# A change to a kernel

A Trainium2 kernel in raw Bass. Each change is traced through the code before it is run; then its result is given, and at the end why.

## The inputs

From the reference program:

~~~python
D_MODEL = 1024
BATCH = 1
SEQ = 128
DEPTH = 2
DEC_BATCH = 1
DEC_SEQ = 512
PAST_LEN = 128
GRID_W = 64
ROPE_BASE = 10000.0
NORM_EPS = 1e-6
NEG_INF = -1e30
QBLOCK = 128
N_BRANCH = 4
BRANCH_W = 256
RET_H = 4
RET_DK = 64
RET_DV = 64
RET_CHUNK = 128
WIN_HQ = 4
WIN_HKV = 2
WIN_HD = 64
WINDOW = 128
WIN_BLOCK = 128
DIFF_H = 4
DIFF_D = 32
DIFF_DV = 2 * DIFF_D
MLA_H = 4
MLA_NOPE = 64
MLA_ROPE = 32
MLA_V = 64
MLA_QRANK = 256
MLA_KVRANK = 128
D_FF = 2816
CONV_W = 3
IN_SPLITS = (RET_H * RET_DK, RET_H * RET_DK, RET_H * RET_DV, RET_H * RET_DV, WIN_HQ * WIN_HD, WIN_HKV * WIN_HD, WIN_HKV * WIN_HD, DIFF_H * 2 * DIFF_D, DIFF_H * 2 * DIFF_D, DIFF_H * DIFF_DV, MLA_QRANK, MLA_KVRANK, MLA_ROPE)
IN_WIDTH = sum(IN_SPLITS)
kernel_name = 'hybrid_diffusion_step'
~~~

The reference program's inputs, by name, type and shape:

~~~text
x_prompt: float32 [1, 128, 1024]
x_sample: float32 [1, 512, 1024]
state_ret: float32 [1, 2, 2, 4, 64, 64]
cache_win_k: float32 [1, 2, 128, 2, 64]
cache_win_v: float32 [1, 2, 128, 2, 64]
cache_diff_k: float32 [1, 2, 128, 4, 64]
cache_diff_v: float32 [1, 2, 128, 4, 64]
cache_mla_ckv: float32 [1, 2, 128, 128]
cache_mla_krope: float32 [1, 2, 128, 32]
c: float32 [1, 1024]
c_ctx: float32 [1024]
w_mod: float32 [2, 1024, 6144]
b_mod: float32 [2, 6144]
g_mix: float32 [2, 1024]
w_in: float32 [2, 1024, 2720]
ret_decay: float32 [2, 2, 4]
win_sink: float32 [2, 4]
diff_lambda: float32 [2, 4, 32]
g_diff: float32 [2, 64]
g_mla_q: float32 [2, 256]
w_mla_uq: float32 [2, 256, 384]
g_mla_kv: float32 [2, 128]
w_mla_ukv: float32 [2, 128, 512]
w_branch: float32 [2, 4, 256, 1024]
w_gate: float32 [2, 1024, 4096]
b_gate: float32 [2, 4096]
w_out: float32 [2, 1024, 1024]
g_ffn: float32 [2, 1024]
w_up: float32 [2, 1024, 5632]
b_up: float32 [2, 5632]
w_conv: float32 [2, 3, 5632]
b_conv: float32 [2, 5632]
w_down: float32 [2, 2816, 1024]
g_final: float32 [1024]
~~~

## The kernel

This version passes the check below. Parts that the changes do not touch are left out, as marked.

~~~python
import math
from contextlib import ExitStack
import numpy as np
import concourse.bass as bass
from concourse import mybir
F32 = mybir.dt.float32
F32R = mybir.dt.float32r
ACT = mybir.ActivationFunctionType
ALU = mybir.AluOpType
AX = mybir.AxisListType
P = 128
D = 1024
KD = D // P
# ... lines 14 to 16 left out
TOK = CTX + LAT
T = TOK // P
NL = LAT // P
HALF = TOK // 2
# ... lines 21 to 27 left out
BW = 256
# ... lines 29 to 31 left out
BANK = 512
# ... lines 33 to 36 left out
G_COLS = [(0, 512), (512, 512), (1024, 512), (1536, 512), (2304, 336), (2048, 336)]
# ... lines 38 to 56 left out
    at, where = 0, {}
# ... lines 58 to 89 left out
MOD_ORDER = [i for p in range(4) for i in (p, p + 4)] + list(range(8, 24))
PAIR_AT = {(g, dh, kh): 4 * g + 2 * dh + kh for g in range(2) for dh in range(2) for kh in range(2)}
def weight_units(li):
    mod = iter(MOD_ORDER[8 if li else 0:])
# ... lines 94 to 104 left out
    for kind, i in MLP:
# ... lines 106 to 110 left out
TURN_BANK = {"in": ((2, 3), (1, 4), (3, 5), (6, 7), (4, 5)), "ffn": ((2, 3), (0, 1), (4, 5), (2, 3), (6, 7))}
# ... lines 112 to 121 left out
RAW = 3
WS = 2
EARLY_HOME = {("mod", 1): RAW, ("mod", 5): RAW + 1, ("mod", 3): RAW + 2, ("mod", 7): RAW + 3}
def unit_homes():
    homes, ring = [], 0
    for kind, i, _, li in UNITS:
# ... lines 128 to 133 left out
HOME = unit_homes()
SPLIT_KEYS = [(kind, i) for kind, i, split, _ in LAYER_UNITS[0] if split]
assert SPLIT_KEYS == [(kind, i) for kind, i, split, _ in LAYER_UNITS[1] if split]
N_SPLIT = len(SPLIT_KEYS)
# ... lines 138 to 156 left out
    kind, i, _, li = UNITS[u]
    return 2 if kind == "up" or kind == "in" and i[0] == 5 or first_block(kind, i, li) is not None else 1
def loaded_count(u):
    return 16 * sum(unit_loads(v) for v in range(u + 1) if HOME[v] == HOME[u])
# ... lines 161 to 171 left out
def fill_order(br):
    n, at = br - 1, (8, 14, 18)[br - 1]
    gate = lambda c: ("gate", 16 * n + c)
    branch = lambda c: ("branch", 16 * n + c)
    mod, row = (lambda k: ("mod", at + k)), (lambda k: ("mod_row", at + k))
# ... lines 177 to 220 left out
def build(nc, a, outs):
# ... lines 222 to 224 left out
    with ctx:
        slab = nc.alloc_sbuf_tensor("slab", [P, (nc.sbuf_usable_end - 1344) // 4], F32)
        top = [1536]
        def at(name, shape, dtype=F32, offset=None):
            size = int(np.prod(shape[1:])) * 4
            if offset is None:
                offset = top[0]
                top[0] += (size + 31) // 32 * 32
            assert offset + size <= nc.sbuf_usable_end - 64, (name, offset + size)
            return nc.alloc_sbuf_tensor_at(name, shape, dtype, offset=offset)
# ... lines 235 to 237 left out
        h_hi, h_lo = at("h_hi", [P, KD, TOK], F32R), at("h_lo", [P, KD, TOK], F32R)
# ... lines 239 to 244 left out
        vcol = at("vcol", [P, 317])
        mcol = at("mcol", [P, 64])
        cond = at("cond", [P, 16])
        cond_c = at("cond_c", [P, KD, 34])
        mod = at("mod", [P, 48, 2])
# ... lines 250 to 269 left out
        BASE = (top[0] + 511) // 512 * 512
        Z0, Z1, TMP, PR, PTR, OR, FM, OTR = (BASE + b for b in (0, 10240, 20480, 26624, 36864, 41984, 47104, 69632))
# ... lines 272 to 282 left out
        probs = at("probs", [P, 4, TOK], offset=PR)
        probs_x = at("probs_x", [P, 2, TOK], offset=FM + 15488)
        probs_t = at("probs_t", [P, 2, T, P], offset=PTR)
        probs_u = {br: at(f"probs_u{br}", [P, 2, T, P], offset=o) for br, o in ((1, FM + 11264), (2, Z0), (3, Z1))}
# ... lines 287 to 292 left out
        sq_kv = at("sq_kv", [P, T, P], offset=PTR)
# ... lines 294 to 300 stand in the diff
        state_c = at("state_c", [P, 4, 64], offset=PR + 8192)
        wq_t, wk_t = at("wq_t", [P, 2, TOK], offset=FM), at("wk_t", [P, 2, KEYS], offset=FM + 5120)
        dq_t, dk_t = at("dq_t", [P, 2, TOK], offset=FM), at("dk_t", [P, 2, KEYS], offset=FM + 5120)
        dq_x = at("dq_x", [P, 2, TOK], offset=Z0 + 5120)
        mq_n, mk_n = at("mq_n", [P, 2, TOK], offset=FM), at("mk_n", [P, 2, KEYS], offset=FM + 10240)
        qr_t, qr_x, kr_t = at("qr_t", [P, TOK], offset=FM + 5120), at("qr_x", [P, TOK], offset=FM + 7680), at("kr_t", [P, KEYS], offset=FM + 16384)
        cq_t, ckv_t = at("cq_t", [P, 2, TOK], offset=PR), at("ckv_t", [P, KEYS], offset=PR + 5120)
# ... lines 308 to 356 left out
        ps = ctx.enter_context(nc.psum_tensor("ps", [P, 8 * BANK], F32))
        def state_of(r, n):
            return state0[:, r] if n == (0, NL - 1)[r] else states[:, r, n]
        def bank(b, lo=0, hi=BANK):
            return ps[:, b * BANK + lo:b * BANK + hi]
# ... lines 362 to 371 left out
        def row_cols(t):
            return slice(t * P, t * P + P)
        def tok2(b):
            return ps[:, b * BANK:(b + 2) * BANK].rearrange("p (a n) -> p a n", a=2)[:, :, 0:HALF]
# ... lines 376 to 378 left out
        class Signal:
            def __init__(self, name, per_layer=1):
                self.sem, self.per = ctx.enter_context(nc.semaphore(name)), per_layer
        raw_loaded = [Signal(f"raw_loaded{i}") for i in range(RAW + len(EARLY_HOME))]
        hi_done, lo_done, lo_vec = Signal("w_high_ready", N_SPLIT), Signal("w_low_ready"), Signal("w_low_by_vector")
# ... lines 384 to 392 stand in the diff
        ahead_done = Signal("modulation_ahead", 4)
        mvec_t, mvec_done = Signal("mod_vectors_transposed"), Signal("mod_vectors_ready")
        mod_done, scl_done = Signal("mod_ready", 20), Signal("scale_ready", 5)
        squared, rms_done, rstd_done, xn_done = Signal("row_squares"), Signal("row_rms"), Signal("row_rstd"), Signal("row_normed")
        t1_act = Signal("modulated_by_scalar")
        turn_mm, t1_done, hh_done, h_done = Signal("normed_turned"), Signal("modulated"), Signal("h_high"), Signal("h_ready")
# ... lines 399 to 402 left out
        b_mm, b_read, acc_sum = Signal("branch_chunk_product", 48), Signal("branch_chunk_gated", 48), Signal("gated_sum", 32)
# ... lines 404 to 410 stand in the diff
        ro_mm, ro_done = Signal("ret_out_product", T), Signal("ret_out_ready", T)
# ... lines 412 to 444 left out
        def counts(li):
            def now(sig, k):
                assert k > 0
                return li * sig.per + k
            return now
# ... lines 450 to 455 left out
        def query(br, t, h, m):
# ... lines 457 to 459 left out
            if br == 2:
                p0 = 64 * (h % 2) + 32 * m
                return dq_t[p0:p0 + 32, h // 2, cols]
            return None
        def keys(br, h, m, k0, n):
            if br == 1:
                return wk_t[64 * (h % 2):64 * (h % 2) + 64, h // 2, k0:k0 + n]
            if br == 2:
                p0 = 64 * (h % 2) + 32 * m
# ... lines 469 to 515 left out
        def unit_source(kind, i, li):
            one = slice(li, li + 1)
            cut = lambda ap: ap.rearrange("l (k p) n -> p (l k) n", p=P)
            if first_block(kind, i, li) is not None:
                b = first_block(kind, i, li)
                src = a["w_mod"][one].rearrange("l (k p) (s n) -> p (l k) s n", p=P, s=6)
# ... lines 522 to 536 left out
            if kind == "up":
                src = a["w_up"][one].rearrange("l (k p) (s f) -> p (l k) s f", p=P, s=2)
# ... lines 539 to 562 left out
        def parts_released(s):
# ... lines 564 to 571 left out
            if kind == "out":
                return (out_mm, T * (i[0] + 1)) if i[1] else (out_half, i[0] + 1)
# ... lines 574 to 581 stand in the diff
            load(rows[48:56, 0, :], vec("g_mix"))
            load(rows[56:64, 0, :], vec("g_ffn"))
            load(rows[64:96, 0, :], vec("b_gate"))
            load(rows[0:44, 1, :], vec("b_up"))
            load(rows[44:88, 1, :], vec("b_conv"))
            load(rows[88:89, 1, :].rearrange("p (a d) -> p a d", a=2), a["g_diff"][one].unsqueeze(1).to_broadcast([1, 2, 64]))
            load(rows[0:44, 2, :], taps(0))
            load(rows[44:88, 2, :], taps(1))
            load(rows[0:44, 3, :], taps(2))
        @block.sync
        def _(sp):
            def load_small(li):
                one = slice(li, li + 1)
                loads = [0]
                def load(dst, src):
                    loads[0] += 1
                    sp.dma_start(dst, src).then_inc(small.sem, 16)
# ... lines 599 to 612 left out
            sp.dma_start(const[:, 0:P], a["const"][:, 0:P]).then_inc(const_in.sem, 16)
            sp.dma_start(crow[0:8, :], a["c_ctx"].rearrange("(k p) -> k p", p=P)).then_inc(const_in.sem, 16)
            sp.dma_start(crow[8:16, :], a["c"].rearrange("b (k p) -> (b k) p", p=P)).then_inc(const_in.sem, 16)
            def load_start():
                sp.dma_start(x[:, 0:1, :], a["x_prompt"].rearrange("b p d -> p b d")).then_inc(start_loaded[0].sem, 16)
# ... lines 618 to 624 stand in the diff
                for kind, i, _, wl in LAYER_UNITS[li]:
                    u = UNIT_AT[wl, kind, i]
                    if li == 0 and (kind, i) == ("gate", (0, 0)):
                        load_small(0)
                        sp.dma_start(const[:, P:n_const], a["const"][:, P:n_const]).then_inc(tables_in.sem, 16)
                    if li + 1 < DEPTH and (kind, i) == ("up", 8):
                        sp.wait_ge(up_mm.sem, now(up_mm, 2))
                        load_rows(sp, li + 1)
                        load_small(li + 1)
                    src, k, n = unit_source(kind, i, wl)
                    dst = raw[HOME[u]][:, 0:k * n].rearrange("p (k n) -> p k n", k=k)
# ... lines 636 to 641 stand in the diff
                        elif unit_loads(u) == 2:
                            (c0, width), d0 = LAST_COLS[part], part * LAST_COLS[0][1]
                            src = a["w_in"][wl:wl + 1, i[1] * 512:(i[1] + 1) * 512, c0:c0 + width].rearrange("l (k p) n -> p (l k) n", p=P)
# ... lines 645 to 650 stand in the diff
                sp.wait_ge(y_done.sem, t + 1)
                dst = y_prompt.rearrange("b p d -> p b d") if t == 0 else y_sample[:, (t - 1) * P:t * P, :].rearrange("b p d -> p b d")
                sp.dma_start(dst, y_tm[:, t:t + 1, :]).then_inc(y_out.sem, 16)
            for half in range(2):
                cols = slice(half * BANK, half * BANK + BANK)
                sp.wait_ge(y_done.sem, T + half)
                sp.dma_start(y_sample[:, (NL - 1) * P:NL * P, cols].rearrange("b p d -> p b d"), y_tm[:, T - 1:T, cols]).then_inc(y_out.sem, 16)
# ... lines 658 to 663 stand in the diff
                    u = split_at(li, s)
                    n = unit_cols(u) // 2 if s in (1, HALF_BY_VECTOR) else unit_cols(u)
                    pool.wait_ge(hi_done.sem, now(hi_done, s + 1))
                    for c0 in range(0, n, 512):
                        c1 = min(n, c0 + 512)
                        ins = nc.gpsimd.tensor_tensor(w_lo[part_slot(li, s)][:, c0:c1], raw[HOME[u]][:, c0:c1], w_hi[part_slot(li, s)][:, c0:c1].bitcast(F32), ALU.subtract)
                    ins.then_inc(lo_done.sem, 1)
        @block.tensor
        def _(pe):
            mm, tr = nc.tensor.matmul, nc.tensor.transpose
            pe.wait_ge(const_in.sem, 48)
            tr(bank(7, 0, 16), crow[:, :], ident[0:16, 0:16]).then_inc(cond_t.sem, 1)
            def turn_vectors(b):
                for s, (n, c0) in enumerate(((96, 0), (89, 96), (88, 185), (44, 273))):
                    last = tr(bank(b, c0, c0 + n), rows[0:n, s, :], ident[0:n, 0:n])
                last.then_inc(vec_t.sem, 1)
            pe.wait_ge(cond_done.sem, 2)
            pe.wait_ge(made.sem, 4)
            for li in range(DEPTH):
                now = counts(li)
                def raw_unit(kind, i=0, layer=li):
                    u = UNIT_AT[layer, kind, i]
                    pe.wait_ge(raw_loaded[HOME[u]].sem, loaded_count(u))
                    _, k, n = unit_shape[u]
                    return raw[HOME[u]][:, 0:k * n].rearrange("p (k n) -> p k n", k=k)
                def split_unit(kind, i, layer=li):
                    s = SPLIT_KEYS.index((kind, i))
                    for sig, count in low_ready(layer, s):
                        pe.wait_ge(sig.sem, count)
                    _, k, n = unit_shape[split_at(layer, s)]
                    return [w[part_slot(layer, s)][:, 0:k * n].rearrange("p (k n) -> p k n", k=k) for w in (w_hi, w_lo)]
# ... lines 695 to 708 left out
                def mod_rows(layer, i, c0):
                    w = raw_unit("mod", i, layer)
                    for k in range(KD):
                        turns = w[:, k, :].rearrange("p (b g j) -> p g b j", g=4, j=32)
                        for g in range(4):
                            last = mm(ps[32 * g:32 * g + 32, c0:c0 + 64].rearrange("p (b j) -> p b j", j=32),
# ... lines 715 to 718 left out
                def mod_pair(p):
                    pe.wait_ge(mod_done.sem, now(mod_done, p))
                    mod_rows(0, p, pair_col(p))
                    mod_rows(0, p + 4, pair_col(p) + 64)
                def mod_first(b):
                    if b:
# ... lines 725 to 731 stand in the diff
                    if n % 4 < 2:
# ... lines 733 to 739 left out
                def mod_transpose(i):
                    pe.wait_ge(row_done.sem, now(row_done, i - 7))
                    pe.wait_ge(mod_done.sem, now(mod_done, i - 4))
                    for m in range(2):
                        c0 = mod_t_col(i) + 2 * m
# ... lines 745 to 752 stand in the diff
                        if k == 0:
                            pe.wait_ge(xn_done.sem, t + 1)
                        last = tr(bank(5, t * P, t * P + P), xn0[:, t, k * P:(k + 1) * P], ident)
                    last.then_inc(turn_mm.sem, 1)
                def turn_rows(layer, which, t):
                    pe.wait_ge(xn_done.sem, ROW_BASE[layer, which] + t + 1)
# ... lines 759 to 761 left out
                    if which == "in" and t == 3:
                        pe.wait_ge(x_down.sem, counts(layer - 1)(x_down, n_down))
                    if which == "ffn" and t == 4:
                        pe.wait_ge(x_out.sem, counts(layer)(x_out, 2 * T))
# ... lines 766 to 768 left out
                def first_product(turns):
                    n = G_COLS[0][1]
                    w_hl = [None, None]
                    for half, tiles in FIRST_SWEEPS:
                        if w_hl[half] is None:
                            w_hl[half] = split_unit("in", (0, half))
                        for t in tiles:
                            if half == 0:
                                pe.wait_ge(h_done.sem, TURN_BASE[li, "in"] + t + 1)
                            for k4 in range(4):
                                k = 4 * half + k4
                                for q, (xi, wi) in enumerate(((0, 0), (0, 1), (1, 0))):
                                    last = mm(bank(t, 0, n), (h_hi, h_lo)[xi][:, k, row_cols(t)], w_hl[half][wi][:, k4, :],
# ... lines 782 to 784 left out
                            elif t == T - 1:
# ... lines 786 to 791 stand in the diff
                        if (g, half) == (0, 0):
                            pe.wait_ge(lo_vec.sem, 1)
                            w_hl = [w[part_slot(li, 0)][:].rearrange("p (k n) -> p k n", k=4) for w in (w_hi, w_lo)]
                        else:
                            w_hl = split_unit("in", (g, half))
                        sweep = 4 if half == 0 else 3 if g == 0 else 0
                        steps = [(k4, t) for k4 in range(sweep) for t in range(T)] + [(k4, t) for t in range(T) for k4 in range(sweep, 4)]
                        for k4, t in steps:
# ... lines 800 to 805 stand in the diff
                            if k == 0 and g in (1, 4) and b < 2:
# ... lines 807 to 811 left out
                            for q, (xi, wi) in enumerate(((0, 0), (0, 1), (1, 0))):
                                last = mm(bank(b, 0, n), (h_hi, h_lo)[xi][:, k, t * P:(t + 1) * P], w_hl[wi][:, k4, :],
# ... lines 814 to 844 left out
                def gate_chunk(q, ks=range(KD)):
                    n, m, half = chunk_at(q)
                    w_hl = split_unit("gate", (n, m // 2))
# ... lines 848 to 853 left out
                def branch_chunk(q):
# ... lines 855 to 858 left out
                    if n == 0:
                        high = w0_hi[:, :, m * P:(m + 1) * P]
                    elif n == 1:
                        high = w1_hi[0][:, :, m * P:(m + 1) * P] if m < 4 else w1_hi[m - 3][:]
                    else:
                        high = w2_hi[m // 2][:, :, m % 2 * P:(m % 2 + 1) * P]
                    w_hl = [high, w3_lo[:, :, m * P:(m + 1) * P]]
# ... lines 866 to 876 left out
                def attention(br, ahead=None):
                    head0 = 4 * T * (br - 1)
                    for i in range(STEPS):
# ... lines 880 to 890 left out
                        if i < 4 * T and br == 2:
# ... lines 892 to 897 left out
                            for col, k0, n, crossed in ranges:
                                for m2 in range(2):
                                    p0 = 64 * ((h + crossed) % 2) + 32 * m2
# ... lines 901 to 905 left out
                        if i < 4 * T and br == 3 and i % 2 == 0:
# ... lines 907 to 918 left out
                            for col, k0, n, crossed in ranges:
                                for odd in range(2):
                                    p0 = 32 * ((h + odd + 2 * crossed) % 4)
# ... lines 922 to 945 left out
                        if LAG <= i < 4 * T + LAG:
# ... lines 947 to 955 left out
                            for j in range(nb):
                                at_ = ps[:, TAIL:TAIL + P] if j == 4 else bank(pt_bank(br, a_), j * P, j * P + P)
                                last = tr(at_, prob(m)[:, j * P:(j + 1) * P], ident)
                            last.then_inc(pt_mm.sem, 1)
# ... lines 960 to 978 stand in the diff
                        pe.wait_ge(t1_done.sem, TURN_BASE[li, "in"] + 4)
                        turn_vectors(7)
                    first_product({(0, 2): lambda: turn_rows(li, "in", 3), (1, 0): lambda: turn_rows(li, "in", 4), (0, 4): turn_rest})
                    pe.wait_ge(vec_done.sem, now(vec_done, 1))
# ... lines 983 to 986 left out
                fill(("gate", 0))
# ... lines 988 to 994 stand in the diff
                        last = tr(bank(2 + t % 2, j * P, j * P + P), z[0][:, t, j * P:(j + 1) * P], ident)
                    last.then_inc(rt_mm.sem, 1)
                fill(("gate", 1))
                for t in range(T):
# ... lines 999 to 1001 left out
                        pe.wait_ge(vc_done.sem, now(vc_done, 1 + t))
# ... lines 1003 to 1016 stand in the diff
                            for j in range(2):
                                last = mm(bank(2 * (t % 2) + odd, j * P, j * P + P), rqk[64 * odd:64 * odd + 64, 2 + j, t * P:(t + 1) * P],
                                          rqk[64 * odd:64 * odd + 64, j, t * P:(t + 1) * P], start=True, stop=True)
# ... lines 1020 to 1051 left out
                for r in range(3):
# ... lines 1053 to 1055 left out
                    for t in range(T + (r == 2)):
                        if r == 2:
                            src = z[0][:, t, 256:384] if t < T else cache[:, 0:128]
                        else:
                            src = z[0][:, t, r * P:(r + 1) * P]
# ... lines 1061 to 1079 left out
                for r in range(4):
# ... lines 1081 to 1084 left out
                    for t in range(T + (r >= 2)):
                        src = z[0][:, t, r * P:(r + 1) * P] if t < T else cache[:, 256 + (r - 2) * P:256 + (r - 1) * P]
# ... lines 1087 to 1212 left out
                def out_sweep(dh, kh, tiles):
                    w_hl = split_unit("out", (dh, kh))
# ... lines 1215 to 1237 left out
                def up_tile(j):
                    w_hl = split_unit("up", j)
# ... lines 1240 to 1254 left out
                def first_up(j, tokens):
                    w_hl = split_unit("up", j)
# ... lines 1257 to 1272 left out
                def down_sweep(g, dh, kh, tiles, ks=None):
# ... lines 1274 to 1276 left out
                    w_hl = split_unit("down", (g, dh, kh))
                    ups = min(FFT, j0 + nj + AHEAD)
                    for t in tiles:
# ... lines 1280 to 1284 left out
                        if kh == 0 and dh == 1 and t >= 3 and (g, 0, 1) in PAIR_AT and li + 1 < DEPTH:
                            sig, count = ahead_read(li + 1, PAIR_AT[g, 0, 1])
                            pe.wait_ge(sig.sem, count)
                            pe.wait_ge(mvec_done.sem, counts(li + 1)(mvec_done, 1))
                        at_ = row_cols(t)
                        for k4 in ks:
# ... lines 1291 to 1294 left out
                            for q, (xi, wi) in enumerate(((0, 0), (0, 1), (1, 0))):
                                last = mm(bank(b), (a_hi, a_lo)[xi][:, sl, at_], w_hl[wi][:, k4, :],
# ... lines 1297 to 1300 left out
                            last.then_inc(down_half.sem, 1)
# ... lines 1302 to 1308 stand in the diff
                        for kh_, tiles in SWEEPS if kh else ():
# ... lines 1310 to 1330 left out
        def _(sc):
# ... lines 1332 to 1342 left out
            for li in range(DEPTH):
# ... lines 1344 to 1377 left out
                def row_rms(which, t, junk):
# ... lines 1379 to 1385 left out
                    src = x[:, t, :] if which == "end" else x[:, t, :].rearrange("p (k n) -> p k n", k=KD)
# ... lines 1387 to 1396 left out
                def row_modulated(which, t):
# ... lines 1398 to 1401 left out
                    for k in range(KD // 2):
                        src = bank(TURN_BANK[which][t][k // 4], k % 4 * P, k % 4 * P + P)
                        ins = act_(hn[:, t % 2, k * P:(k + 1) * P], src, ACT.Identity, scale=scl[:, i, k, w:w + 1], bias=mod[:, 24 * i + k, w:w + 1])
                    ins.then_inc(t1_act.sem, 1)
                def row_high(which, t):
                    sc.wait_ge(t1_done.sem, TURN_BASE[li, which] + t + 1)
                    sc.wait_ge(t1_act.sem, ROW_BASE[li, which] - T + t + 1)
                    act_(h_hi[:, :, row_cols(t)], hn[:, t % 2, :].rearrange("p (k n) -> p k n", k=KD), ACT.Copy).then_inc(hh_done.sem, 1)
# ... lines 1410 to 1440 left out
                def mixer_norm():
                    if li:
# ... lines 1443 to 1454 stand in the diff
                            round_unit()
                def take_z(g, tiles=range(T)):
                    n, b0 = G_COLS[g][1], Z_BASE[g]
                    for t in tiles:
                        sc.wait_ge(z_mm.sem, now(z_mm, T * g + t + 1))
                        b = (b0 + t) % 8
                        if g >= 4:
                            first, rest = ((z[1][:, t, 256:512], z5[:, t, 0:80]), (z[1][:, t, 0:256], z5[:, t, 80:160]))[g - 4]
                            act_(first, bank(b, 0, 256), ACT.Copy)
                            act_(rest, bank(b, 256, n), ACT.Copy).then_inc(z_done.sem, 1)
                            continue
                        act_(z[{1: 1}.get(g, 0)][:, t, :], bank(b, 0, n), ACT.Copy).then_inc(z_done.sem, 1)
                def store(dst, src):
                    sc.dma_start(dst, src).then_inc(cache_out.sem, 16)
# ... lines 1469 to 1474 left out
                def take_heads(br, t):
                    sc.wait_ge(pv_mm.sem, now(pv_mm, 2 * (T * (br - 1) + t + 1)))
                    src = bank(6, 0, BW).rearrange("p (k n) -> p k n", k=2)
                    if br == 2:
                        act_(o_sq[:, :, t * P:(t + 1) * P], src, ACT.Square)
                    act_(o_t[br % 2][:, :, t * P:(t + 1) * P], src, ACT.Copy).then_inc(oev_done.sem, 1)
# ... lines 1481 to 1484 left out
                def take_gate(q):
# ... lines 1486 to 1489 left out
                    dst = gs[:, q % 4, :] if n else acc[:, m, half * HALF:(half + 1) * HALF]
# ... lines 1491 to 1562 left out
                round_unit()
                take_z(1)
# ... lines 1565 to 1574 stand in the diff
                    for j in range(2):
                        store(o_state[0, one, r, 2 * j:2 * j + 2].rearrange("l e d v -> (l e d) v"), state_c[:, 2 * r + j, :])
# ... lines 1577 to 1580 left out
                for t in range(T):
# ... lines 1582 to 1585 left out
                    src = bank(4 + t % 2, 0, BW).rearrange("p (k n) -> p k n", k=2)
                    act_(ret_sq[:, :, t * P:(t + 1) * P], src, ACT.Square)
                    act_(o_t[0][:, :, t * P:(t + 1) * P], src, ACT.Copy).then_inc(ro_done.sem, 1)
                round_unit()
                sc.wait_ge(branch_loaded.sem, now(branch_loaded, 16))
                act_(w0_hi[:].rearrange("p k n -> p (k n)"), w_br[:].rearrange("p k n -> p (k n)"), ACT.Copy).then_inc(w0_high.sem, 1)
# ... lines 1592 to 1599 left out
                for r in range(3):
# ... lines 1601 to 1606 left out
                    else:
                        act_(wq_t[:, r, :], bank((4, 0)[r], 0, TOK), ACT.Copy).then_inc(qk_done.sem, 1)
# ... lines 1609 to 1734 left out
                for kind, j in MLP:
# ... lines 1736 to 1749 left out
                    if kind == "up":
# ... lines 1751 to 1759 left out
                        act_(a_hi[:, j % ACT_SLOTS, CTX:TOK], act[:, 1 + CTX:1 + TOK], ACT.Copy).then_inc(ah_done.sem, 1)
# ... lines 1761 to 1775 left out
        def _(ve):
            V = nc.vector
            tt, ts, stt = V.tensor_tensor, V.tensor_scalar, V.scalar_tensor_tensor
            V.memset(ones[:], 1.0).then_inc(made.sem, 1)
            V.memset(eps_c[:], EPS).then_inc(made.sem, 1)
            V.memset(lam_init[:], LAM0).then_inc(made.sem, 1)
            V.memset(cond_c[:], 0.0).then_inc(made.sem, 1)
            ve.wait_ge(made.sem, 4)
            ve.wait_ge(cond_t.sem, 1)
            V.tensor_copy(cond[:], bank(7, 0, 16)).then_inc(cond_raw.sem, 1)
# ... lines 1786 to 1790 left out
            V.tensor_copy(cond_c[:, :, 2:4], cond_k).then_inc(cond_done.sem, 1)
# ... lines 1792 to 1798 stand in the diff
            def row_rstd(n, t):
                ve.wait_ge(rms_done.sem, n)
                V.reciprocal(st5[:, 1, t:t + 1], st5[:, 0, t:t + 1]).then_inc(rstd_done.sem, 1)
            for li in range(DEPTH):
                now = counts(li)
                def take_mod(i):
                    ve.wait_ge(mod_t.sem, now(mod_t, i - 7))
                    c0 = mod_t_col(i)
                    tt(mod[:, 2 * i:2 * i + 2, :], ps[:, c0:c0 + 4].rearrange("p (m w) -> p m w", m=2),
                       vcol[:, BMOD + 2 * i:BMOD + 2 * i + 2].unsqueeze(2).to_broadcast([P, 2, 2]), ALU.add).then_inc(mod_done.sem, 1)
                def take_direct(i):
                    ve.wait_ge(mod_mm.sem, now(mod_mm, i + 1))
                    V.transpose(mod_turned[:, 2:4, :].rearrange("p b r -> p (b r)"), ps[:, mod_col(i):mod_col(i) + 64]).then_inc(vstep.sem, 1)
                    ve.wait_ge(vstep.sem, step())
                    tt(mod[:, 2 * i:2 * i + 2, :], mod_turned[:, 2:4, 0:2],
                       vcol[:, BMOD + 2 * i:BMOD + 2 * i + 2].unsqueeze(2).to_broadcast([P, 2, 2]), ALU.add).then_inc(mod_done.sem, 1)
                def take_ahead(n):
                    ve.wait_ge(mvec_done.sem, li + 2)
                    ve.wait_ge(mod_mm.sem, counts(li + 1)(mod_mm, n + 1))
                    c0, i, half = ahead_col(n), MOD_ORDER[n], slice(2 * (n % 2), 2 * (n % 2) + 2)
                    V.transpose(mod_turned[:, half, :].rearrange("p b r -> p (b r)"), ps[:, c0:c0 + 64]).then_inc(vstep.sem, 1)
                    ve.wait_ge(vstep.sem, step())
                    sig, count = ahead_read(li + 1, n)
                    tt(mod[:, 2 * i:2 * i + 2, :], mod_turned[:, half, 0:2],
                       mcol[:, 2 * i:2 * i + 2].unsqueeze(2).to_broadcast([P, 2, 2]), ALU.add).then_inc(sig.sem, 1)
# ... lines 1824 to 1827 left out
                def take_pair(p):
                    ve.wait_ge(mvec_done.sem, 1)
# ... lines 1830 to 1862 left out
                def row_modulated(layer, which, t):
# ... lines 1864 to 1867 left out
                    for k in range(KD // 2, KD):
                        src = bank(TURN_BANK[which][t][k // 4], k % 4 * P, k % 4 * P + P)
# ... lines 1870 to 1913 left out
                def low_weights(key, c0, c1, layer):
                    s = SPLIT_KEYS.index(key)
                    u = split_at(layer, s)
                    ve.wait_ge(*(first_high.sem, 1) if (layer, s, c0) == (0, 0, 0) else (hi_done.sem, counts(layer)(hi_done, s + 1)))
                    tt(w_lo[part_slot(layer, s)][:, c0:c1], raw[HOME[u]][:, c0:c1], w_hi[part_slot(layer, s)][:, c0:c1].bitcast(F32), ALU.subtract)\
# ... lines 1919 to 1935 stand in the diff
                    channel_modulated(1)
                    low_weights(("in", (0, 0)), 512, 2048, 0)
                    for k in range(2, KD + 1):
# ... lines 1939 to 1944 left out
                        if k == 4:
                            low_weights(("in", (0, 1)), 0, 2048, 0)
# ... lines 1947 to 2078 left out
                ts(vcol[:, GDIFF:GDIFF + 1], vcol[:, GDIFF:GDIFF + 1], one_minus[:], None, ALU.mult).then_inc(vstep.sem, 1)
# ... lines 2080 to 2089 left out
                def centre(ap, n):
                    V.tensor_reduce(st5[:, 0, 0:n], ap, AX.X, ALU.add).then_inc(vstep.sem, 1)
# ... lines 2092 to 2095 left out
                def centre_values(t):
                    ve.wait_ge(z_done.sem, now(z_done, T + t + 1))
# ... lines 2098 to 2106 stand in the diff
                keys_decayed(1)
                centre(state0[:].rearrange("p r j d -> p (r j) d"), 4)
                for t in range(1, T):
# ... lines 2110 to 2115 stand in the diff
                V.tensor_copy(state_c[:].rearrange("p c d -> p (c d)"), bank(4, 0, 256)).then_inc(st_out.sem, 1)
                for r in range(2):
# ... lines 2118 to 2127 left out
                for t in range(T):
                    ve.wait_ge(rs_mm.sem, now(rs_mm, t + 1))
                    if t >= 2:
                        ve.wait_ge(ro_mm.sem, now(ro_mm, t - 1))
# ... lines 2132 to 2138 stand in the diff
                    stt(ret_g[:, :, t * P:(t + 1) * P], ret_g[:, :, t * P:(t + 1) * P], 1.0, bank(6, 0, BW).rearrange("p (k n) -> p k n", k=2),
                        ALU.add, ALU.mult).then_inc(rg_done.sem, 1)
                def widen(rec):
                    V.reciprocal(st5[:, 3, :], st5[:, 2, :]).then_inc(vstep.sem, 1)
                    ve.wait_ge(vstep.sem, step())
                    return V.tensor_copy(rec[:].rearrange("p a j d -> p (a j) d"), st5[:, 3, :].unsqueeze(2).to_broadcast([P, 4 * T, 64]))
# ... lines 2145 to 2158 left out
                V.tensor_copy(flat(o0_hi[:]), flat(o_t[0][:])).then_inc(o0_high.sem, 1)
# ... lines 2160 to 2348 left out
~~~

## The check

Each version is built for the chip and then run in the instruction-level simulator with its race detector on. The run must end, and the outputs must be finite and agree with the reference within bounds. A version can fail by a data race, a semaphore race, a deadlock, NaN or inf, wrong values, a read of memory that it has not written, or a refusal by the build. The simulator fills memory that was never written with NaN and refuses most reads of bytes that still belong to an earlier tile.

## Change 1, to the kernel above

~~~diff
--- before.py
+++ after.py
@@ -294,7 +294,7 @@
         rqk = at("rqk", [P, 4, TOK], offset=FM)
         dmask = at("dmask", [P, 4, P], offset=FM + 10240)
         qdec = at("qdec", [P, 4, P], offset=FM + 12288)
-        kd = at("kd", [P, 2, 8, 64], offset=FM + 14336)
+        kd = [at(f"kd{t}", [P, 8, 64], offset=FM + 14336 + 2048 * t if t < 2 else PR + 2048 * (t - 2)) for t in range(T)]
         states = at("states", [P, 2, NL, 2, 64], offset=FM + 18432)
         st_dec = at("st_dec", [P, 2, 4, P], offset=PR)
         q_dec = at("q_dec", [P, 2, 4, P], offset=PR + 4096)
@@ -384,9 +384,10 @@
         half_mm = Signal("in_first_half", 6)
         N_ROWS, N_SMALL = 10, 15
         rows_in, small = Signal("rows_loaded", 16 * N_ROWS), Signal("small_loaded", 16 * N_SMALL)
+        first_rows, first_piece = Signal("first_rows_loaded"), Signal("first_w_piece_loaded")
+        first_mod, first_scale, first_high = (Signal(n) for n in ("first_mod_ready", "first_scale_ready", "first_w_high_ready"))
         start_loaded = [Signal(f"start_loaded{t}") for t in range(T)]
         const_in, tables_in, made = Signal("const_loaded"), Signal("tables_loaded"), Signal("constants_made")
-        first_mod, first_scale, first_high = (Signal(n) for n in ("first_mod_ready", "first_scale_ready", "first_w_high_ready"))
         cond_t, cond_raw, cond_sig, cond_done = (Signal(n) for n in ("cond_t", "cond_raw", "cond_sigmoid", "cond_ready"))
         vec_t, vec_done = Signal("vectors_transposed"), Signal("vectors_ready")
         mod_mm, (row_done, mod_t) = Signal("mod_product", 24), (Signal(n, DIRECT_MOD - 8) for n in ("mod_row_ready", "mod_transposed"))
@@ -404,7 +405,7 @@
         cache_out = Signal("cache_written", 16 * 10)
         tab_arg, tab_exp = Signal("decay_arguments", 2), Signal("decay_exponents", 2)
         kdec_done, dmask_done = Signal("key_decay_ready"), Signal("decay_mask_ready")
-        rt_mm, rt_done = Signal("ret_transposed", T), Signal("ret_qk_ready", T)
+        rt_mm, rt_even, rt_odd = Signal("ret_transposed", T), Signal("ret_qk_even_ready", 3), Signal("ret_qk_odd_ready", 2)
         kd_done, u_mm = Signal("keys_decayed", T), Signal("state_products", T)
         st_out, s_done = Signal("context_state"), Signal("states_ready")
         rs_mm, rst_done = Signal("ret_scores", T), Signal("ret_decayed", 2 * T)
@@ -574,8 +575,9 @@
             return up_mm, i + 1
         def load_rows(issuer, li):
             one = slice(li, li + 1)
+            landed = rows_in if li else first_rows
             def load(dst, src):
-                issuer.dma_start(dst, src).then_inc(rows_in.sem, 16)
+                issuer.dma_start(dst, src).then_inc(landed.sem, 16)
             vec = lambda n: a[n][one].rearrange("l (k p) -> (l k) p", p=P)
             taps = lambda w: a["w_conv"][one, w:w + 1].rearrange("l w (k p) -> (l w k) p", p=P)
             load(rows[0:48, 0, :], vec("b_mod"))
@@ -618,7 +620,6 @@
                 for t in range(1, T):
                     sp.dma_start(x[:, t:t + 1, :], a["x_sample"][:, (t - 1) * P:t * P, :].rearrange("b p d -> p b d")).then_inc(start_loaded[t].sem, 16)
             load_start()
-            load_rows(sp, 0)
             for li in range(DEPTH):
                 now = counts(li)
                 one = slice(li, li + 1)
@@ -636,6 +637,10 @@
                     if unit_before(u) is not None:
                         for sig, count in raw_released(unit_before(u)):
                             sp.wait_ge(sig.sem, count)
+                    if li == 0 and (kind, i) == ("in", (0, 0)):
+                        sp.dma_start(dst[:, 0:1, :], src[:, 0:1, :]).then_inc(first_piece.sem, 16)
+                        first_rest = (dst[:, 1:4, :], src[:, 1:4, :], raw_loaded[HOME[u]])
+                        continue
                     for part in range(unit_loads(u)):
                         if kind == "up" or first_block(kind, i, wl) is not None:
                             sp.dma_start(dst[:, :, part * P:(part + 1) * P], src[:, :, part]).then_inc(raw_loaded[HOME[u]].sem, 16)
@@ -645,6 +650,8 @@
                             sp.dma_start(dst[:, :, d0:d0 + width], src).then_inc(raw_loaded[HOME[u]].sem, 16)
                         else:
                             sp.dma_start(dst, src).then_inc(raw_loaded[HOME[u]].sem, 16)
+                    if li == 0 and (kind, i) == ("mod", 4):
+                        sp.dma_start(first_rest[0], first_rest[1]).then_inc(first_rest[2].sem, 16)
             sp.wait_ge(up_mm.sem, DEPTH * up_mm.per)
             sp.dma_start(g_fin[:], a["g_final"].unsqueeze(0).to_broadcast([P, D])).then_inc(gfin.sem, 16)
             for t in range(T - 1):
@@ -658,6 +665,7 @@
             sp.wait_ge(y_out.sem, 16 * (T + 1))
         @block.gpsimd
         def _(pool):
+            load_rows(pool, 0)
             for li in range(DEPTH):
                 now = counts(li)
                 for s in range(2 if li == 0 else 1, N_SPLIT):
@@ -725,7 +733,6 @@
                         pe.wait_ge(first_mod.sem, 1)
                     mod_rows(0, 4 * b, pair_col(0) + 64 * b)
                 def keep_warm(n):
-                    pe.wait_ge(xn_done.sem, 1)
                     for _ in range(n):
                         mm(bank(4), ident, xn0[:, 0, 0:BANK], start=True, stop=True)
                 def mod_ahead(n, g):
@@ -745,8 +752,6 @@
                         last = mm(ps[:, c0:c0 + 2], mod_row[:, i % 2, m * P:(m + 1) * P], c("fold", 0, 2), start=True, stop=True)
                     last.then_inc(mod_t.sem, 1)
                 def turn_channels(k):
-                    if k == 0:
-                        pe.wait_ge(vec_done.sem, 1)
                     if k:
                         pe.wait_ge(t1_done.sem, k)
                     for t in range(T):
@@ -786,6 +791,15 @@
                                 last.then_inc(half_mm.sem, 1)
                             if (half, t) in turns:
                                 turns[half, t]()
+                def first_channels(k, w_hl, behind):
+                    pe.wait_ge(hh_done.sem, k + 1)
+                    for q, (xi, wi) in enumerate(((0, 0), (0, 1), (1, 0))):
+                        if q == 2:
+                            pe.wait_ge(h_done.sem, k + 1)
+                        for t in range(T):
+                            mm(bank(t, 0, G_COLS[0][1]), (h_hi, h_lo)[xi][:, k, row_cols(t)], w_hl[wi][:, k, :], start=k == 0 and q == 0, stop=False)
+                        if (k, ("high", "low")[q % 2]) in behind and q < 2:
+                            behind[k, ("high", "low")[q]]()
                 def in_product(g, between=None, behind=()):
                     n, base = G_COLS[g][1], Z_BASE[g]
                     for half in range(2):
@@ -800,6 +814,12 @@
                             k = 4 * half + k4
                             if (g, k, t) == (0, 1, 0):
                                 split_unit("in", (0, 0))
+                            if g == 0 and k < 2:
+                                if t == 0:
+                                    first_channels(k, w_hl, behind)
+                                if (k, t) in behind:
+                                    behind[k, t]()
+                                continue
                             if g == 0 and t == 0:
                                 pe.wait_ge(h_done.sem, k + 1)
                             b = (base + t) % 8
@@ -960,19 +980,19 @@
                         for item in filling(br, i)[1:]:
                             fill(item)
                 if li == 0:
-                    pe.wait_ge(rows_in.sem, 16 * N_ROWS)
-                    turn_vectors(6)
+                    pe.wait_ge(first_rows.sem, 16 * N_ROWS)
+                    turn_vectors(2)
+                    turn_channels(0)
+                    mod_first(0)
                     keep_warm(1)
-                    mod_first(0)
-                    turn_channels(0)
-                    keep_warm(2)
                     turn_channels(1)
                     def behind_channel(k):
                         turn_channels(k + 2)
-                        if k in (0, 1, 3):
-                            mod_pair((1, 2, None, 3)[k])
+                        if k in (2, 3):
+                            mod_pair(k)
                     behind = {(k, 4): lambda k=k: behind_channel(k) for k in range(KD - 2)}
-                    behind[0, 0] = lambda: mod_first(1)
+                    behind[0, "high"] = lambda: mod_first(1)
+                    behind[1, "low"] = lambda: mod_pair(1)
                     in_product(0, behind=behind)
                 else:
                     def turn_rest():
@@ -988,7 +1008,8 @@
                 for t in range(T):
                     pe.wait_ge(z_done.sem, now(z_done, t + 1))
                     if t >= 2:
-                        pe.wait_ge(rt_done.sem, now(rt_done, t - 1))
+                        turned_out = (rt_even, rt_odd)[t % 2]
+                        pe.wait_ge(turned_out.sem, now(turned_out, t // 2))
                     else:
                         pe.wait_ge(z_done.sem, now(z_done, t + 3))
                     for j in range(4):
@@ -1003,14 +1024,15 @@
                     for r in range(2):
                         for h in range(4):
                             p0, c0 = 64 * (h % 2), 256 * (t % 2) + 128 * r + 64 * (h // 2)
-                            last = mm(ps[p0:p0 + 64, (4 + t // 2) * BANK + c0:(4 + t // 2) * BANK + c0 + 64], kd[:, t % 2, 4 * r + h, :],
+                            last = mm(ps[p0:p0 + 64, (4 + t // 2) * BANK + c0:(4 + t // 2) * BANK + c0 + 64], kd[t][:, 4 * r + h, :],
                                       z[1][:, t, 64 * h:64 * h + 64], start=True, stop=True)
                     last.then_inc(u_mm.sem, 1)
                 fill(("gate", 2))
                 for i in range(T + 1):
                     if i < T:
                         t = i
-                        pe.wait_ge(rt_done.sem, now(rt_done, T))
+                        pe.wait_ge(rt_even.sem, now(rt_even, 3))
+                        pe.wait_ge(rt_odd.sem, now(rt_odd, 2))
                         if t >= 2:
                             pe.wait_ge(rst_done.sem, now(rst_done, 2 * t - 2))
                         for odd in range(2):
@@ -1302,7 +1324,7 @@
                         if (g, dh) == (len(UP_GROUPS) - 1, 1) and li + 1 < DEPTH and (kh, t) in ((0, 3), (0, 4), (1, 4)):
                             turn_rows(li + 1, "in", {(0, 3): 0, (0, 4): 1, (1, 4): 2}[kh, t])
                 def turn_mod_vectors():
-                    pe.wait_ge(rows_in.sem, counts(li + 1)(rows_in, 16 * N_ROWS))
+                    pe.wait_ge(rows_in.sem, counts(li)(rows_in, 16 * N_ROWS))
                     tr(bank(7, 0, 64), rows[0:64, 0, :], ident[0:64, 0:64]).then_inc(mvec_t.sem, 1)
                 def down_tiles(g, dh, kh):
                     if (g, dh) == (len(UP_GROUPS) - 1, 1):
@@ -1443,12 +1465,13 @@
                         norm_rows("in")
                         return
                     u = split_at(0, 0)
-                    sc.wait_ge(raw_loaded[HOME[u]].sem, loaded_count(u))
+                    sc.wait_ge(first_piece.sem, 16)
                     act_(w_hi[part_slot(0, 0)][:, 0:BANK], raw[HOME[u]][:, 0:BANK], ACT.Copy).then_inc(first_high.sem, 1)
                     for k in range(KD):
                         sc.wait_ge(t1_done.sem, k + 1)
                         act_(h_hi[:, k, :], t1[:, k % 2, :], ACT.Copy).then_inc(hh_done.sem, 1)
                         if k == 0:
+                            sc.wait_ge(raw_loaded[HOME[u]].sem, loaded_count(u))
                             act_(w_hi[part_slot(0, 0)][:, BANK:2048], raw[HOME[u]][:, BANK:2048], ACT.Copy).then_inc(hi_done.sem, 1)
                             nxt[0] += 1
                         if k in (3, 6):
@@ -1565,10 +1588,9 @@
                 round_unit()
                 sc.wait_ge(x_stored.sem, now(x_stored, 16))
                 take_gate(0)
-                for t in range(T):
+                for t in range(0, T, 2):
                     sc.wait_ge(rt_mm.sem, now(rt_mm, t + 1))
-                    act_(rqk[:, :, t * P:(t + 1) * P], bank(2 + t % 2).rearrange("p (j n) -> p j n", j=4), ACT.Copy)\
-                        .then_inc(rt_done.sem, 1)
+                    act_(rqk[:, :, t * P:(t + 1) * P], bank(2).rearrange("p (j n) -> p j n", j=4), ACT.Copy).then_inc(rt_even.sem, 1)
                 take_gate(1)
                 sc.wait_ge(st_out.sem, now(st_out, 1))
                 for r in range(2):
@@ -1792,7 +1814,7 @@
             step = Steps()
             def take_vectors(li):
                 ve.wait_ge(vec_t.sem, counts(li)(vec_t, 1))
-                V.tensor_copy(vcol[:], bank(7 if li else 6, 0, 317)).then_inc(vec_done.sem, 1)
+                V.tensor_copy(vcol[:], bank(7 if li else 2, 0, 317)).then_inc(vec_done.sem, 1)
                 ve.wait_ge(vec_done.sem, counts(li)(vec_done, 1))
                 ts(vcol[:, BGATE:BGATE + 32], vcol[:, BGATE:BGATE + 32], 0.5, None, ALU.mult).then_inc(vstep.sem, 1)
                 ve.wait_ge(vstep.sem, step())
@@ -1919,17 +1941,16 @@
                         .then_inc(lo_vec.sem, 1)
                 def mixer_norm():
                     for t in range(T):
-                        if t == 4:
-                            take_vectors(0)
-                            V.tensor_copy(mcol[:], vcol[:, 0:64]).then_inc(mvec_done.sem, 1)
                         row_rstd(t + 1, t)
                         ve.wait_ge(start_loaded[t].sem, 16)
                         ve.wait_ge(rstd_done.sem, t + 1)
                         ts(xn0[:, t, :], x[:, t, :], st5[:, 1, t:t + 1], None, ALU.mult).then_inc(xn_done.sem, 1)
+                    take_vectors(0)
+                    V.tensor_copy(mcol[:], vcol[:, 0:64]).then_inc(mvec_done.sem, 1)
+                    low_weights(("in", (0, 0)), 0, 512, 0)
                     take_first(0)
                     ve.wait_ge(first_scale.sem, 1)
                     channel_modulated(0)
-                    low_weights(("in", (0, 0)), 0, 512, 0)
                     channel_low(0)
                     take_first(1)
                     ve.wait_ge(scl_done.sem, 1)
@@ -2098,9 +2119,7 @@
                     centre(z[1][:, t, 0:256].rearrange("p (h d) -> p h d", h=4), 4)
                 def keys_decayed(t):
                     ve.wait_ge(z_done.sem, now(z_done, t + 1))
-                    if t >= 2:
-                        ve.wait_ge(u_mm.sem, now(u_mm, t - 1))
-                    tt(kd[:, t % 2].rearrange("p (r h) d -> p r h d", r=2),
+                    tt(kd[t][:].rearrange("p (r h) d -> p r h d", r=2),
                        z[0][:, t, 256:512].rearrange("p (h d) -> p h d", h=4).unsqueeze(1).to_broadcast([P, 2, 4, 64]),
                        kdec[:].unsqueeze(3).to_broadcast([P, 2, 4, 64]), ALU.mult).then_inc(kd_done.sem, 1)
                 keys_decayed(0)
@@ -2110,6 +2129,10 @@
                     centre_values(t)
                 for t in range(2, T):
                     keys_decayed(t)
+                for t in range(1, T, 2):
+                    ve.wait_ge(rt_mm.sem, now(rt_mm, t + 1))
+                    V.tensor_copy(rqk[:, :, t * P:(t + 1) * P], bank(3).rearrange("p (j n) -> p j n", j=4)).then_inc(rt_odd.sem, 1)
+                ve.wait_ge(u_mm.sem, now(u_mm, 1))
                 centre_values(0)
                 u_at = lambda t, r: bank(4 + t // 2, 256 * (t % 2) + 128 * r, 256 * (t % 2) + 128 * r + 128).rearrange("p (j d) -> p j d", j=2)
                 ve.wait_ge(u_mm.sem, now(u_mm, T))
@@ -2132,7 +2155,8 @@
                     src = ps[:, 2 * (t % 2) * BANK:(2 * (t % 2) + 2) * BANK].rearrange("p (e n) -> p e n", e=2)[:, :, 0:256]
                     tt(st_dec[:, t % 2].rearrange("p (e j) n -> p e (j n)", e=2), src, dmask[:].rearrange("p (e j) n -> p e (j n)", e=2), ALU.mult)\
                         .then_inc(rst_done.sem, 1)
-                    ve.wait_ge(rt_done.sem, now(rt_done, t + 1))
+                    ready = (rt_even, rt_odd)[t % 2]
+                    ve.wait_ge(ready.sem, now(ready, t // 2 + 1))
                     tt(q_dec[:, t % 2].rearrange("p (r j) n -> p r j n", r=2), rqk[:, 0:2, t * P:(t + 1) * P].unsqueeze(1).to_broadcast([P, 2, 2, P]),
                        qdec[:].rearrange("p (r j) n -> p r j n", r=2), ALU.mult).then_inc(rst_done.sem, 1)
                     ve.wait_ge(rg_act.sem, now(rg_act, t + 1))
~~~

### Trace

1. Hunks in order.
- `kd` becomes five [P,8,64] tensors: kd0 and kd1 at FM+14336 and FM+16384, kd2 to kd4 at PR, PR+2048, PR+4096.
- New signals `first_rows`, `first_piece`; `rt_done` splits into `rt_even` (3 per layer) and `rt_odd` (2).
- `load_rows` increments `first_rows` for layer 0 and `rows_in` otherwise; `load_rows(sp, 0)` moves to GpSimd.
- Sync: unit ("in",(0,0)) of layer 0 loads in two DMAs, the first on `first_piece`, the rest after ("mod",4).
- PE: `keep_warm` loses its `xn_done` wait; `turn_channels(0)` loses its `vec_done` wait; `first_channels` is new for g=0, k<2; the layer-0 start is reordered and `turn_vectors` goes from bank 6 to bank 2; waits on rt signals and `rows_in` are recounted.
- Scalar: waits on `first_piece`; copies only even t from bank 2.
- Vector: `take_vectors(0)` reads bank 2, after the norm loop; `low_weights` moves earlier; `keys_decayed` loses its `u_mm` wait; odd t are copied from bank 3; a new `u_mm` wait precedes `centre_values(0)`.

2. `rows_in` counts. Layer 0 now adds 160 to `first_rows`, and PE waits for 160. Layer 1 adds 160 to `rows_in`. `counts(0)(rows_in,160)` = 0·160+160 = 160, which matches. Both waits take the full count of ten DMAs. Any other wait on `rows_in` would be in lines left out.

3. Split load. `dst[:,0:1,:]` with n=512 is `raw[:,0:512]`, the range scalar copies after `first_piece >= 16`. The rest adds 16 to `raw_loaded[HOME[u]]`; `unit_loads` is 1 for ("in",(0,0)), so `loaded_count` is unchanged. Scalar waits on it before reading `BANK:2048`. Whether ("in",(0,0)) precedes ("mod",4) in `LAYER_UNITS[0]` is left out. Vector's `low_weights(...,0,512,0)` waits on `first_high`, which follows `first_piece`, so both operands have landed. `load_rows` on GpSimd has no printed cast or transpose and is legal there.

4. Bank 2 at the start. Does `first_channels(0)` overwrite bank 2 (t=2) before vector reads the vectors out? It waits `hh_done >= 1`. Scalar raises that after `t1_done >= 1`, from `channel_modulated(0)`. In `take_vectors` vector runs `ve.wait_ge(vec_done.sem, 1)` straight after the copy from bank 2, and that is before `channel_modulated(0)`. The chain orders the read before the write. `turn_channels(0)` writes `bank(5, t*P, ...)` for t=0..4, columns up to 640, so banks 5 and 6. The removed `vec_done` wait guarded bank 6, which the vectors no longer use. `keep_warm(1)` reads `xn0[:,0]` after `turn_channels(0)` has waited `xn_done >= 1..5`. Which bank `mod_first(0)` writes depends on `pair_col`, left out.

5. Start-up cycle? PE: `turn_vectors`, `turn_channels(0)` (needs `xn_done` 5, raised with no PE dependency printed but the earlier `cond_t` transpose), `mod_first(0)`, `turn_channels(1)` (needs `t1_done` 1). Vector: norm loop, `take_vectors`, `low_weights` (`lo_vec` 1), `take_first(0)`, `channel_modulated(0)`, `channel_low(0)`. Then in `first_channels(0)`: q=0, `mod_first(1)` (needs `first_mod` 1, by name from `take_first(0)`), q=1, q=2 waiting `h_done >= 1`. At t=4 `turn_channels(2)` waits `t1_done >= 2`, which needs `take_first(1)` and so `mod_first(1)`, already issued. k=1: `split_unit` waits for the low parts; vector's second `low_weights` follows `channel_modulated(1)`. `mod_pair(1)` now comes after q=1 of k=1; pairs 2 and 3 follow at k=2,3. The printed waits can all be met. Accumulation starts only at k=0,q=0, once per bank 0..4, and the condition `q < 2` keeps the `behind` index valid.

6. rt signals. PE transposes t into bank 2+t%2. t=2 waits `rt_even` 1 (t=0 copied), t=3 waits `rt_odd` 1 (t=1), t=4 waits `rt_even` 2 (t=2). Each guards the previous reader of the same bank. Scalar reads bank 2 and vector bank 3, never together on one bank. Vector's consumer waits are even 1, odd 1, even 2, odd 2, even 3, within 3 and 2 per layer. Vector copies t=1 after `keys_decayed(4)`, which needs `z_done` 5 from scalar's `take_z`, issued before the rt copies. PE at t=3 needs only that copy, so no cycle forms. The scores wait for even 3 and odd 2, all of `rqk`.

7. kd0, kd1. Each is 8·64·4 = 2048 bytes: FM+14336..18432, ending where `states` begins, as before. Each has one write per layer, so the removed `u_mm` wait had no further job there.

8. kd2..kd4 against later users. Bytes PR..PR+6144 overlap `st_dec` (PR..PR+4096) and `q_dec` (PR+4096..8192); `state_c` at PR+8192 is clear. PE reads `kd[t]` in the matmuls that raise `u_mm`. Vector runs `ve.wait_ge(u_mm.sem, now(u_mm, T))` before it writes `st_dec` and `q_dec`. The Trainium skill, "TensorE: Matmul & The Clock Gate", states that matmuls complete in program order, so the increment on `last` covers the eight reads. Each `kd[t]` is written in full under its own name, and each raises `kd_done`; PE's wait on it is left out.

9. kd2..kd4 against earlier users. Could the writes meet a reader of `probs`, `cq_t` or `ckv_t` at PR? Those belong to later attention branches, or to layer 0 when layer 1 writes. `keys_decayed(t)` waits `z_done`, which descends from layer 1's input product on PE, after all layer-0 matmuls. Other tensors at PR, such as `xn0`, are among the lines left out (272–282, 287–292 and 308–356). Of the printed retention tensors, the old code wrote those at PR only later, behind `u_mm` T, so this write is earlier than theirs.

10. `centre_values(0)`. It changes `z[1][:,0,0:256]`, which PE reads in state product 0. The old guard was `keys_decayed(2)` waiting `u_mm` 1; the new `ve.wait_ge(u_mm.sem, now(u_mm, 1))` replaces it. For t=1..4 PE waits `vc_done` before it reads. The old waits for `u_mm` 2 and 3 are covered by the wait for T before anything else printed. `st5` scratch is used in the same order on vector.

11. Bank 3 before vector's new read. It is written by PE's transposes, signalled by `rt_mm` t+1 on `last`. Later PE writes to bank 3 (scores, odd t) wait `rt_odd` 2 first. Gate chunks between them use banks that are left out; scalar's `take_gate` reading while vector reads bank 3 would collide only if a gate sat in bank 3, where transposes are live.

12. Weighing. No printed line yields a certain fault. The riskiest new access is PE's write of bank 2 over the transposed vectors, closed by `ve.wait_ge(vec_done.sem, ...)` through `t1_done` and `hh_done`. Next is the early write of kd2..kd4 at PR, closed on the later side by the `u_mm` T wait. A data race from unseen neighbours at PR or in the mod banks is possible but not shown. The forecast is a pass.

Verdict before the run: it passes the check (chance of passing: 66 in 100).

### Result

The version failed with a data race.

~~~text
RaceCondition: Single-core race (core 0)
WRITE(raw1_54) without proper synchronization with prior op WRITE(raw1_54) that updates raw_loaded1 to 432, but this WRITE only waited on raw_loaded1 >= 416. Both are SDMA packets (numbered per (queue, engine) ring, over the whole run, in the order their producers registered them): prior is packets on HWDGE queue of SP (qSPDynamicHW) engines 0,1,2,3,4,5,6,7,8,9,10,11,12,13,14,15 (#135 on engine 0); current is packets on HWDGE queue of SP (qSPDynamicHW) engines 0,1,2,3,4,5,6,7,8,9,10,11,12,13,14,15 (#136 on engine 0): same ring (engine 0), but no packet from #135 up to (not including) #136 carr [cut]
Prior Instruction I-396 :  SP DMACopy wait:S[w_low_ready]>=41 out=[dt.float32@raw1_54_set:[[2048, 128], [256, 8], [1, 256]]] in=[dt.float32@in_w_mod_set+6292480:[[6144, 128], [786432, 8], [1, 256]]] queue=qSPDynamicHW mode=Copy oob_is_err=True cce_op=AluOpType.bypass single_packet=False ant_dge_precooked=True  update:S[raw_loaded1]+=16
Current Instruction I-397 :  SP DMACopy out=[dt.float32@raw1_54_set+512:[[2048, 128], [512, 3], [1, 512]]] in=[dt.float32@in_w_in_set+348160:[[2720, 128], [348160, 3], [1, 512]]] queue=qSPDynamicHW mode=Copy oob_is_err=True cce_op=AluOpType.bypass single_packet=False ant_dge_precooked=True  update:S[raw_loaded1]+=16
~~~

## Trying a fix

Two SP loads write `raw1_54` unordered. I-396, which raises `raw_loaded1` to 432, reads `w_mod` at 6292480 = 1024·6144 + 4·256: layer 1's ("mod", 4). I-397, ordered only behind count 416, reads `w_in` at 348160 = 128·2720, three blocks of 512: `first_rest`. The message is cut after "carr".

`LAYER_UNITS[li]` also carries units of layer `wl` = 1, loaded ahead. The added test `li == 0 and (kind, i) == ("mod", 4)` therefore matches twice, and the second match re-sends `first_rest` over the new modulation weights, adding 16 that `loaded_count` omits. Waiting between the loads would still destroy those weights.

The repair must select layer 0's unit by `wl`. The ("in", (0, 0)) test likely matches once: the printed ahead path concerns modulation units.

~~~diff
--- before.py
+++ after.py
@@ -651,5 +651,5 @@
                         else:
                             sp.dma_start(dst, src).then_inc(raw_loaded[HOME[u]].sem, 16)
-                    if li == 0 and (kind, i) == ("mod", 4):
+                    if (kind, i, wl) == ("mod", 4, 0):
                         sp.dma_start(first_rest[0], first_rest[1]).then_inc(first_rest[2].sem, 16)
             sp.wait_ge(up_mm.sem, DEPTH * up_mm.per)
~~~

With `wl` in the test, `first_rest` goes out once, after layer 0's ("mod", 4), so `raw_loaded1` again counts what `loaded_count` predicts and layer 1's unit stays intact. The split load and its place are kept. The failing load came late in layer 0, so the new start and the early `kd` writes had likely run once already. The remaining risk is layer 1, with the second use of PR and the recounted `rows_in`; a pass is expected. Chance of passing: 87 in 100.

The patched version passed the check.

The run confirms that testing `wl` removes the second `first_rest`; the patched version was not run on a chip. The patch cures the fault: the load goes out once, for layer 0's ("mod", 4), and no wait is added. It gives up no part of the change. The pass covers the change as a whole; no hunk was tested alone, and that the ("in", (0, 0)) test holds once rested on left-out lines.

## Why change 1 failed

The rule that decides the case comes from the Trainium skill, "DMA: Bandwidth & Descriptors": sharing a queue does not order the writes of two DMAs, and the order a kernel author has is a wait on the first one's completion semaphore. Before the change, each load into a home that had held an earlier unit stood behind the `raw_released` waits; the repeated load had no wait on the load of layer 1's ("mod", 4), issued just before it into the same home.

A chip would be harmed (not run). Up to 1536 of the 2048 floats per partition of that unit of layer 1's modulation weights would hold `w_in` data, and the extra 16 would put `raw_loaded1` ahead of `loaded_count` for every later unit in that home.

The trace in hindsight. Step 3 went wrong. It stated "The rest adds 16 to `raw_loaded[HOME[u]]` ... so `loaded_count` is unchanged" and asked only whether ("in",(0,0)) precedes ("mod",4). It assumed that the new condition fires once and never checked `li` against `wl`. Step 1's "loads in two DMAs" rests on the same assumption: three were issued.

The printed code pointed the other way, though the lines that put layer 1's units into `LAYER_UNITS[0]` are left out. The loop unpacks `wl` and indexes `UNIT_AT[wl, kind, i]`. `MOD_ORDER[8 if li else 0:]` drops the first eight mod units (0, 4, 1, 5, 2, 6, 3, 7) from layer 1's own list, and `take_ahead` consumes modulation products of layer `li + 1` during layer `li`. So the rest added 32, not 16.

Step 12's "No printed line yields a certain fault" passed over the added test: the printed lines pointed to its fault, though only the left-out lines or the run could make it certain. The possible race it named for kd2 to kd4 at `PR` is not the reported one; the patched version keeps those lines and passes.

To carry over. When a change adds a one-time DMA inside a loop under a condition on a key such as `(kind, i)`, count how often that condition holds, and check whether it tests the loop's layer or the unit's own layer when units are loaded ahead.
